# A change to a kernel

A Trainium2 kernel in Tile for eight cores. Each change is traced through the code before it is run; then its result is given, and at the end why.

## The inputs

From the reference program:

~~~python
D_MODEL = 1024
BATCH = 1
SEQ = 512
DEPTH = 1
D_POOL = D_MODEL // 2
POOL_WINDOWS = (2, 4, 8, 16)
POOL_GROUP = D_POOL // len(POOL_WINDOWS)
D_GLA_V = D_MODEL // 2
GLA_HEADS = 4
GLA_DK = (D_GLA_V // 2) // GLA_HEADS
GLA_DV = D_GLA_V // GLA_HEADS
GLA_RANK = 16
GATE_NORM = 16.0
GLA_CHUNK = 64
D_IN = D_POOL + 2 * GLA_HEADS * GLA_DK + 2 * D_GLA_V + 2 * GLA_RANK
N_EXPERTS = 32
N_GROUPS = 4
EXPERTS_PER_GROUP = N_EXPERTS // N_GROUPS
TOP_K = 2
D_FF = 512
MOE_BLOCK = 512
EPS = 1e-6
kernel_name = "hybrid_pool_gla_groupmoe_adaln_encoder"
_drawn_inputs = setup_float32
def setup_float32(seed: int = 0) -> dict:
    key = jax.random.key(0)
    ks = jax.random.split(key, 20)
    f32 = jnp.float32
    nrm = lambda k, shape, scale: jax.random.normal(k, shape, f32) * scale
    L, D = DEPTH, D_MODEL
    return {
        "x": nrm(ks[0], (BATCH, SEQ, D), 1.0),
        "c": nrm(ks[1], (BATCH, D), 1.0),
        "w_mod": nrm(ks[2], (L, D, 6 * D), 0.5 * D ** -0.5),
        "b_mod": nrm(ks[3], (L, 6 * D), 0.02),
        "w_in": nrm(ks[4], (L, D, D_IN), D ** -0.5),
        "w_pool": nrm(ks[5], (L, len(POOL_WINDOWS), POOL_GROUP, POOL_GROUP), POOL_GROUP ** -0.5),
        "pool_scale": 1.0 + nrm(ks[6], (L, D_POOL), 0.02),
        "w_gk_up": nrm(ks[7], (L, 2, GLA_RANK, GLA_HEADS * GLA_DK), GLA_RANK ** -0.5),
        "b_gk": nrm(ks[8], (L, 2, GLA_HEADS * GLA_DK), 0.1),
        "gla_norm_g": 1.0 + nrm(ks[9], (L, GLA_DV), 0.02),
        "w_out": nrm(ks[10], (L, D, D), D ** -0.5),
        "w_router": nrm(ks[11], (D, N_EXPERTS), D ** -0.5),
        "b_router": nrm(ks[12], (N_EXPERTS,), 0.01),
        "w1": nrm(ks[13], (L, N_EXPERTS, D, D_FF), D ** -0.5),
        "w3": nrm(ks[14], (L, N_EXPERTS, D, D_FF), D ** -0.5),
        "w2": nrm(ks[15], (L, N_EXPERTS, D_FF, D), D_FF ** -0.5),
        "final_g": 1.0 + nrm(ks[16], (D,), 0.02),
    }
def setup_float32(seed=0):
    import zlib
    import numpy as np
    out = dict(_drawn_inputs(seed))
    spreads = {}
    factors = {'pool_scale': 5.452, 'b_gk': 4.255, 'gla_norm_g': 4.331, 'final_g': 2.869}
    for name, (base, spread) in spreads.items():
        noise = np.random.default_rng([zlib.crc32(name.encode()), seed]).standard_normal(out[name].shape)
        drawn = base * np.exp(spread * noise) if base else spread * noise
        out[name] = __import__('jax').numpy.asarray(drawn.astype(out[name].dtype))
    for name, factor in factors.items():
        out[name] = (out[name] * factor).astype(out[name].dtype)
    return out
def setup_inputs():
    return {k: jnp.asarray(v).astype(jnp.bfloat16) for k, v in setup_float32(0).items()}
~~~

## The kernel

This version passes the check below. Parts that the changes do not touch are left out, as marked.

~~~python
import numpy as np
import concourse.bass as bass
from concourse import mybir
from concourse.kernels.custom_comms.operand import get_peer_info
from concourse.libnrt import PhysicalAddress
from concourse.replica_groups import logical_to_physical_core_id
A8 = ("core_a", "core_b", "hbm")
G8 = [list(range(8))]
bf = mybir.dt.bfloat16
f32 = mybir.dt.float32
i32 = mybir.dt.int32
u32 = mybir.dt.uint32
AF = mybir.ActivationFunctionType
OP = mybir.AluOpType
AX = mybir.AxisListType
CAP = 64
EPS = 1e-6
def input_shard_spec():
    return {
        "c": (None, A8),
        "w_mod": (None, A8, None),
        "w1": (None, A8, None, None),
        "w3": (None, A8, None, None),
        "w2": (None, A8, None, None),
    }
def _np_bf16(a):
    return np.asarray(a, dtype=np.float32).astype(mybir.dt.np(bf))
CONST = {}
def _const_table():
    cols = []
    off = 0
    def add(name, a):
        nonlocal off
        full = np.zeros((128, a.shape[1]), np.float32)
        full[: a.shape[0]] = a
        CONST[name] = (off, a.shape[1])
        cols.append(full)
        off += a.shape[1]
    p = np.arange(128)
    add("ident", np.eye(128))
    add("maskU", (p[:, None] <= p[None, :]) * 1.0)
    add("tri", ((p[:64, None] < (p[None, :] % 64)) * 1.0))
    sel = np.zeros((128, 32))
    for R in range(8):
        for i in range(16):
            sel[R * 16 + i, (R % 2) * 16 + i] = 1
    add("sel", sel)
    add("pair", ((p[:, None] % 64) == (p[None, :] % 64)) * 1.0)
    add("slots", np.tile(np.arange(1, CAP + 1)[None], (128, 1)))
    uj = np.zeros((128, 56))
    for e in range(4):
        for t in range(7):
            uj[:, e * 7 + t] = CAP * (t + 1)
            uj[:, 28 + e * 7 + t] = e
    add("uj", uj)
    add("io32", np.tile(np.arange(32)[None], (128, 1)))
    add("iog", np.tile((np.arange(32) // 8)[None], (128, 1)))
    return np.concatenate(cols, 1)
def _sel_table():
    out = np.zeros((32, 2176), np.float32)
    for v in range(4):
        for jj in range(4):
            o = (v * 4 + jj) * 128
            out[v * 8 + jj, o:o + 64] = 1
            out[v * 8 + 4 + jj, o + 64:o + 128] = 1
    out[0, 2048:2112] = 1
    out[1, 2112:2176] = 1
    return out
MCOLS = 770
def _core_table():
    out = np.zeros((8, 128, MCOLS), np.float32)
    for r in range(8):
        h, s = r // 2, r % 2
        w = (2, 4, 8, 16)[h]
        t = np.arange(256) + 256 * s
        lo = np.clip(t - w // 2, 0, 511)
        hi = np.clip(t - w // 2 + w - 1, 0, 511)
        cnt = (hi - lo + 1).astype(np.float32)
        def blk(src):
            m = ((src[:, None] >= lo[None]) & (src[:, None] <= hi[None])) / cnt[None]
            return m - (src[:, None] == t[None])
        out[r, :, 0:256] = blk(256 * s + np.arange(128))
        out[r, :, 256:512] = blk(256 * s + 128 + np.arange(128))
        out[r, :8, 512:768] = blk(256 - 8 * s + np.arange(8))
        out[r, :64, 768] = s
        out[r, 64:, 768] = 1 - s
        out[r, :64, 769] = 0
        out[r, 64:, 769] = 1
    return out.reshape(8 * 128, MCOLS)
def kernel(tc, ins, outs):
    nc = tc.nc
    V, S, P, T, SY = nc.vector, nc.scalar, nc.gpsimd, nc.tensor, nc.sync
    ctab_np = _const_table()
    NCOL = ctab_np.shape[1]
    ctab = nc.inline_tensor(_np_bf16(ctab_np), name="ctab")
    ctab2 = nc.inline_tensor(_np_bf16(_sel_table()), name="ctab2")
    mtab = nc.inline_tensor(_np_bf16(_core_table()), name="mtab")
    import contextlib
    with contextlib.ExitStack() as st:
        pp = st.enter_context(tc.psum_pool(name="ps", bufs=8))
        pool = st.enter_context(tc.sbuf_pool(name="sb", bufs=1))
        cnt = [0]
        early = contextlib.ExitStack()
        cur = [early.enter_context(tc.sbuf_pool(name="early", bufs=1))]
        MAIN = {"ct", "idf", "ones", "pairf", "epst", "wrf", "rbb", "iouf", "onesf", "wz", "x1", "fgb", "brb", "xo", "wrg", "hTf"}
        def sb(shape, dt, name):
            keep = name in MAIN or name[:3] in ("vec", "w1_", "w3_", "w2_")
            return (pool if keep else cur[0]).tile(shape, dt, name=name)
        def ps(shape=(128, 512), dt=f32):
            cnt[0] += 1
            return pp.tile(list(shape), dt, name=f"ps{cnt[0]}", tag="b")
        x = ins["x"][0]
        pid_s = SY.partition_id()
        hs = SY.snap(pid_s // 2)
        ss_ = SY.snap(pid_s % 2)
        pid_p = P.partition_id()
        hp = P.snap(pid_p // 2)
        cs = sb([128, 1], bf, "cs")
        SY.dma_start(out=cs[:], in_=ins["c"].rearrange("a b -> b a"))
        wm = sb([128, 6144], bf, "wm")
        wmod = ins["w_mod"][0]
        SY.dma_start(out=wm[:, 0:2048], in_=wmod[:, 0:2048])
        ct = sb([128, NCOL], bf, "ct")
        SY.dma_start(out=ct[:, 0:128], in_=ctab[:, 0:128])
        def C(name, rows=128):
            o, n = CONST[name]
            return ct[0:rows, o:o + n]
        xh = sb([128, 2, 1024], bf, "xh")
        for t in range(2):
            SY.dma_start(out=xh[:, t], in_=x[bass.ds(ss_ * 256 + t * 128, 128), :])
        xl = sb([8, 1024], bf, "xl")
        SY.dma_start(out=xl[:], in_=x[bass.ds(256 - ss_ * 8, 8), :])
        bm = sb([48, 128], bf, "bm")
        SY.dma_start(out=bm[:], in_=ins["b_mod"][0].rearrange("(j p) -> j p", p=128))
        win = ins["w_in"][0].rearrange("(k p) n -> p k n", p=128)
        wr_ = sb([128, 8, 32], bf, "wr_")
        SY.dma_start(out=wr_[:], in_=win[:, :, 2048:2080])
        wkk = sb([128, 8, 128], bf, "wkk")
        SY.dma_start(out=wkk[:, :, 0:64], in_=win[:, :, bass.ds(hs * 64 + 768, 64)])
        wgk = sb([32, 128], bf, "wgk")
        P.memset(wgk[:], 0.0)
        gk = ins["w_gk_up"][0]
        P.dma_start(out=wgk[0:16, 0:64], in_=gk[0][:, bass.ds(hp * 64, 64)])
        P.dma_start(out=wgk[16:32, 64:128], in_=gk[1][:, bass.ds(hp * 64, 64)])
        bgk = sb([128, 1], bf, "bgk")
        bg = ins["b_gk"][0].unsqueeze(2)
        for d_ in range(2):
            P.dma_start(out=bgk[d_ * 64:d_ * 64 + 64], in_=bg[d_][bass.ds(hp * 64, 64)])
        wqq = sb([128, 8, 128], bf, "wqq")
        SY.dma_start(out=wqq[:, :, 0:64], in_=win[:, :, bass.ds(hs * 64 + 512, 64)])
        wvu = sb([128, 8, 256], bf, "wvu")
        SY.dma_start(out=wvu[:, :, 0:128], in_=win[:, :, bass.ds(hs * 128 + 1024, 128)])
        SY.dma_start(out=wvu[:, :, 128:256], in_=win[:, :, bass.ds(hs * 128, 128)])
        SY.dma_start(out=ct[:, 128:NCOL], in_=ctab[:, 128:NCOL])
        wg = sb([128, 8, 128], bf, "wg")
        SY.dma_start(out=wg[:], in_=win[:, :, bass.ds(hs * 128 + 1536, 128)])
        mt = sb([128, MCOLS], bf, "mt")
        SY.dma_start(out=mt[:], in_=mtab[bass.ds(pid_s * 128, 128), :])
        wpl = sb([128, 128], bf, "wpl")
        SY.dma_start(out=wpl[:], in_=ins["w_pool"][0][bass.ds(hs, 1)].rearrange("a c d -> (a c) d"))
        ng = sb([128, 1], bf, "ng")
        P.dma_start(out=ng[:], in_=ins["gla_norm_g"].rearrange("a b -> b a"))
        psc = sb([128, 1], bf, "psc")
        P.dma_start(out=psc[:], in_=ins["pool_scale"].rearrange("a b -> b a")[bass.ds(hp * 128, 128)])
        for q in range(4):
            SY.dma_start(out=wm[:, 2048 + q * 1024:3072 + q * 1024], in_=wmod[:, 2048 + q * 1024:3072 + q * 1024])
        ct2 = sb([32, 2176], bf, "ct2")
        SY.dma_start(out=ct2[:], in_=ctab2[:, :])
        fgl = sb([2, 512], bf, "fgl")
        P.dma_start(out=fgl[:], in_=ins["final_g"].rearrange("(e f) -> e f", e=2))
        brt = sb([1, 32], bf, "brt")
        P.dma_start(out=brt[:], in_=ins["b_router"].rearrange("(a e) -> a e", a=1))
        wo = sb([128, 2, 1024], bf, "wo")
        for j in range(2):
            SY.dma_start(out=wo[:, j], in_=ins["w_out"][0][bass.ds(hs * 128 + j * 512, 128), :])
        xo = sb([128, 512], bf, "xo")
        xv = x.rearrange("(s t S i) (e f) -> e S t s i f", s=2, t=2, S=8, e=2)
        for dh in range(2):
            for t in range(2):
                SY.dma_start(out=xo[dh * 64 + t * 32:dh * 64 + t * 32 + 32, :],
                             in_=xv[dh][bass.ds(pid_s, 1)][:, t].rearrange("S s i f -> (S s) i f"))
        wrt = sb([128, 8, 32], bf, "wrt")
        SY.dma_start(out=wrt[:], in_=ins["w_router"].rearrange("(k p) e -> p k e", p=128))
        W1 = sb([128, 4, 8, 512], bf, "w1_")
        W3 = sb([128, 4, 8, 512], bf, "w3_")
        W2 = sb([128, 4, 4, 1024], bf, "w2_")
        w1 = [W1[:, e] for e in range(4)]
        w3 = [W3[:, e] for e in range(4)]
        w2 = [W2[:, e] for e in range(4)]
        pieces = []
        for pr in range(2):
            for e in (2 * pr, 2 * pr + 1):
                for k in range(8):
                    pieces.append((w1[e][:, k], ins["w1"][0, e][k * 128:(k + 1) * 128, :]))
                for k in range(8):
                    pieces.append((w3[e][:, k], ins["w3"][0, e][k * 128:(k + 1) * 128, :]))
            for f in range(4):
                for e in (2 * pr, 2 * pr + 1):
                    for hf in range(2):
                        cs_ = slice(hf * 512, (hf + 1) * 512)
                        pieces.append((w2[e][:, f, cs_], ins["w2"][0, e][f * 128:(f + 1) * 128, cs_]))
        def bulk(n, gate=None):
            last = None
            for _ in range(min(n, len(pieces))):
                d_, s_ = pieces.pop(0)
                if last is None:
                    if gate is not None:
                        P.tensor_copy(out=d_[0:1, 0:1], in_=gate)
                    last = SY.dma_start(out=d_, in_=s_)
                else:
                    with tc.issue_after(last.ins if hasattr(last, "ins") else last):
                        last = SY.dma_start(out=d_, in_=s_)
        idn = C("ident")
        idf = sb([128, 128], f32, "idf")
        P.tensor_copy(out=idf[:], in_=idn)
        maskU = C("maskU")
        P.tensor_copy(out=wkk[:, :, 64:128], in_=wkk[:, :, 0:64])
        P.tensor_copy(out=wqq[:, :, 64:128], in_=wqq[:, :, 0:64])
        maskL = sb([128, 128], bf, "maskL")
        P.tensor_scalar(out=maskL[:], in0=maskU, scalar1=-1.0, scalar2=1.0, op0=OP.mult, op1=OP.add)
        ones = sb([128, 128], bf, "ones")
        P.memset(ones[:], 1.0)
        epst = sb([128, 1], f32, "epst")
        P.memset(epst[:], EPS)
        pairf = sb([128, 128], f32, "pairf")
        P.tensor_copy(out=pairf[:], in_=C("pair"))
        bgf = sb([128, 2], f32, "bgf")
        P.tensor_scalar(out=bgf[:, 0:1], in0=bgk[:], scalar1=-1.0, scalar2=None, op0=OP.mult)
        ngf = sb([128, 2], f32, "ngf")
        P.tensor_scalar(out=ngf[:, 0:1], in0=ng[:], scalar1=1.0, scalar2=None, op0=OP.mult)
        P.tensor_copy(out=ngf[:, 1:2], in_=psc[:])
        mkf = sb([128, 2], f32, "mkf")
        P.tensor_copy(out=mkf[:], in_=mt[:, 768:770])
        onesf = sb([128, 256], f32, "onesf")
        P.memset(onesf[:], 1.0)
        wrf = sb([128, 8, 32], f32, "wrf")
        P.tensor_copy(out=wrf[:], in_=wrt[:])
        def inst(i):
            return i.ins if hasattr(i, "ins") else i
        def rsqrt_mean(dst, ssum, n):
            r = dst.shape[0]
            q = S.activation(out=dst, in_=ssum, func=AF.Sqrt, scale=1.0 / n, bias=epst[0:r, :])
            V.reciprocal(out=dst, in_=dst)
            return q
        iouf = sb([128, 64], f32, "iouf")
        P.tensor_copy(out=iouf[:, 0:32], in_=C("io32"))
        P.tensor_copy(out=iouf[:, 32:64], in_=C("iog"))
        wz = sb([128, 512], bf, "wz")
        V.memset(wz[:], 0.0)
        pwz = ps()
        def warm(n, src):
            for _ in range(n):
                T.matmul(pwz[:], wz[:, 0:128], src, start=True, stop=True)
        def sigmoid_exp(dst, src, tmp, scale=-1.0):
            S.activation(out=tmp, in_=src, func=AF.Exp, scale=scale)
            V.tensor_scalar(out=tmp, in0=tmp, scalar1=1.0, scalar2=None, op0=OP.add)
            V.reciprocal(out=dst, in_=tmp)
        cf = sb([128, 4], f32, "cf")
        spd = sb([128, 1], f32, "spd")
        ch = sb([128, 2], bf, "ch")
        sigmoid_exp(cf[:, 1:2], cs[:], cf[:, 0:1])
        V.tensor_tensor(out=cf[:, 2:3], in0=cf[:, 1:2], in1=cs[:], op=OP.mult)
        S.activation(out=spd[:], in_=cf[:, 0:1], func=AF.Sqrt)
        V.tensor_copy(out=ch[:, 0:1], in_=cf[:, 2:3])
        V.tensor_tensor(out=cf[:, 3:4], in0=cf[:, 2:3], in1=ch[:, 0:1], op=OP.subtract)
        V.tensor_copy(out=ch[:, 1:2], in_=cf[:, 3:4])
        modc = sb([128, 48], f32, "modc")
        def exchange(*items):
            with tc.collective(replica_groups=G8, shared_outs=[o for o, _, _ in items], sems=len(items)) as cc:
                incs = [cc.remote_dma_broadcast_einops(o, i, remote_sem=q, **kw) for (o, i, kw), q in zip(items, cc.sems)]
                for (o, _, _), q, n in zip(items, cc.sems, incs):
                    cc.wait_inc(q, n, acquire=[o])
        AG = {"repeat": "R p f -> S p R f"}
        A2A = {"rearrange": "R P S F -> S P R F"}
        def mod_part(j0, j1, nm):
            n = j1 - j0
            pm = ps([128, n, 2])
            for j in range(n):
                T.matmul(pm[:, j], wm[:, (j0 + j) * 128:(j0 + j + 1) * 128], ch[:], start=True, stop=True)
            mp = sb([128, n, 2], f32, nm + "p")
            V.tensor_copy(out=mp[:], in_=pm[:])
            mq = sb([128, n], f32, nm + "q")
            V.tensor_tensor(out=mq[:], in0=mp[:, :, 0], in1=mp[:, :, 1], op=OP.add)
            mg = sb([128, 8, n], f32, nm + "g")
            return mg, mq
        def mod_fin(j0, j1, mg, eng):
            if eng is V:
                V.tensor_reduce(out=modc[:, j0:j1], in_=mg[:].rearrange("p r j -> p j r"), axis=AX.X, op=OP.add)
                V.tensor_tensor(out=modc[:, j0:j1], in0=modc[:, j0:j1], in1=bmt[:, j0:j1], op=OP.add)
            else:
                n = j1 - j0
                eng.tensor_tensor(out=mg[:, 0:4], in0=mg[:, 0:4], in1=mg[:, 4:8], op=OP.add)
                eng.tensor_tensor(out=mg[:, 0:2], in0=mg[:, 0:2], in1=mg[:, 2:4], op=OP.add)
                eng.tensor_tensor(out=mg[:, 0], in0=mg[:, 0], in1=mg[:, 1], op=OP.add)
                eng.tensor_tensor(out=modc[:, j0:j1], in0=mg[:, 0], in1=bmt[:, j0:j1], op=OP.add)
        mga, mqa = mod_part(0, 16, "ma")
        exchange((mga[:], mqa[:], AG))
        warm(5, wm[:, 0:512])
        pbm = ps([128, 48], bf)
        T.transpose(pbm[:], bm[:], idn[0:48, 0:48])
        bmt = sb([128, 48], f32, "bmt")
        V.tensor_copy(out=bmt[:], in_=pbm[:])
        V.tensor_scalar(out=bmt[:, 8:16], in0=bmt[:, 8:16], scalar1=1.0, scalar2=None, op0=OP.add)
        V.tensor_scalar(out=bmt[:, 32:40], in0=bmt[:, 32:40], scalar1=1.0, scalar2=None, op0=OP.add)
        warm(5, xh[:, 1, 0:512])
        ssq = sb([128, 4], f32, "ssq")
        P.memset(ssq[:], 1.0)
        xn = sb([128, 2, 1024], bf, "xn")
        xnl = sb([8, 1024], bf, "xnl")
        S.activation(out=xn[:, 0], in_=xh[:, 0], func=AF.Square, accum_out=ssq[:, 0:1])
        V.scalar_tensor_tensor(out=xn[:, 1], in0=xh[:, 1], scalar=1.0, in1=xh[:, 1], op0=OP.mult, op1=OP.mult, accum_out=ssq[:, 1:2])
        S.activation(out=xnl[:], in_=xl[:], func=AF.Square, accum_out=ssq[0:8, 2:3])
        rst = sb([128, 4], f32, "rst")
        rst_q = rsqrt_mean(rst[:, 0:3], ssq[:, 0:3], 1024)
        with tc.issue_after(inst(rst_q)):
            S.activation(out=spd[:], in_=cf[:, 0:1], func=AF.Softplus)
        for t in range(2):
            V.tensor_scalar(out=xn[:, t], in0=xh[:, t], scalar1=rst[:, t:t + 1], scalar2=None, op0=OP.mult)
        V.tensor_scalar(out=xnl[:], in0=xl[:], scalar1=rst[0:8, 2:3], scalar2=None, op0=OP.mult)
        mod_fin(0, 16, mga, V)
        hT = sb([128, 8, 264], bf, "hT")
        for k in range(8):
            pt = ps([128, 264], bf)
            for t in range(2):
                T.transpose(pt[:, t * 128:(t + 1) * 128], xn[:, t, k * 128:(k + 1) * 128], idn)
            T.transpose(pt[:, 256:264], xnl[:, k * 128:(k + 1) * 128], idn[0:8, 0:8])
            if k % 2 == 0:
                V.tensor_scalar(out=hT[:, k], in0=pt[:], scalar1=modc[:, 8 + k:9 + k], scalar2=modc[:, k:k + 1], op0=OP.mult, op1=OP.add)
            else:
                S.activation(out=hT[:, k], in_=pt[:], func=AF.Identity, scale=modc[:, 8 + k:9 + k], bias=modc[:, k:k + 1])
        pr_ = ps([32, 256])
        for k in range(8):
            T.matmul(pr_[:], wr_[:, k], hT[:, k, 0:256], start=k == 0, stop=k == 7)
        rT = sb([32, 256], bf, "rT")
        V.tensor_copy(out=rT[:], in_=pr_[:])
        pre = ps([128, 256])
        T.matmul(pre[:], wgk[:], rT[:], start=True, stop=True)
        def zgrp(w, n=256):
            t_ = ps([128, n])
            for k in range(8):
                T.matmul(t_[:], w[:, k], hT[:, k, 0:n], start=k == 0, stop=k == 7)
            return t_
        pk = zgrp(wkk)
        pq = zgrp(wqq)
        vb = sb([128, 2, 128], bf, "vb")
        ub = sb([128, 2, 128], bf, "ub")
        def vu(t):
            t_ = ps([128, 256])
            for k in range(8):
                T.matmul(t_[:], hT[:, k, t * 128:(t + 1) * 128], wvu[:, k], start=k == 0, stop=k == 7)
            S.copy(out=vb[:, t], in_=t_[:, 0:128])
            V.tensor_copy(out=ub[:, t], in_=t_[:, 128:256])
        vu(0)
        L = sb([128, 256], f32, "L")
        S.activation(out=L[:], in_=pre[:], func=AF.Softplus, scale=-1.0, bias=bgf[:, 0:1])
        tanhd = sb([128, 1], f32, "tanhd")
        S.activation(out=tanhd[:], in_=L[:, 0:1], func=AF.Exp, scale=-1.0)
        E = sb([128, 256], f32, "E")
        V.tensor_tensor_scan(out=E[:], data0=onesf[:], data1=L[:], initial=0.0, op0=OP.mult, op1=OP.subtract)
        av = sb([128, 8], f32, "av")
        P.memset(av[:], 0.0)
        P.tensor_copy(out=av[0:64, 0:1], in_=E[0:64, 255:256])
        V.scalar_tensor_tensor(out=E[64:128], in0=L[64:128], scalar=-1.0, in1=E[64:128], op0=OP.mult, op1=OP.subtract)
        P.tensor_tensor(out=av[64:128, 1:2], in0=E[64:128, 255:256], in1=L[64:128, 255:256], op=OP.add)
        cen = sb([128, 4], f32, "cen")
        Ecol = E[:].rearrange("p (n i) -> p n i", n=2)[:, :, 63]
        V.tensor_scalar(out=cen[:, 0:2], in0=Ecol, scalar1=1.0 / 16, scalar2=None, op0=OP.mult)
        V.tensor_scalar(out=cen[:, 2:4], in0=Ecol, scalar1=-1.0 / 16, scalar2=None, op0=OP.mult)
        eq = sb([128, 2, 128], f32, "eq")
        ek = sb([128, 2, 128], f32, "ek")
        for n in range(2):
            S.activation(out=ek[:, n], in_=E[:, 128 * n:128 * n + 128], func=AF.Exp, scale=-1.0 / 16, bias=cen[:, n:n + 1])
        for n in range(2):
            S.activation(out=eq[:, n], in_=E[:, 128 * n:128 * n + 128], func=AF.Exp, scale=1.0 / 16, bias=cen[:, 2 + n:3 + n])
        ar = sb([128, 8], f32, "ar")
        sc16 = sb([128, 2], f32, "sc16")
        P.tensor_scalar(out=sc16[:], in0=av[:, 0:2], scalar1=1.0 / 16, scalar2=None, op0=OP.mult)
        P.tensor_scalar(out=ar[:, 0:2], in0=cen[:, 2:4], scalar1=sc16[:, 0:1], scalar2=None, op0=OP.add)
        P.tensor_scalar(out=ar[:, 2:4], in0=cen[:, 0:2], scalar1=sc16[:, 1:2], scalar2=None, op0=OP.subtract)
        P.tensor_tensor(out=ar[0:64, 4:5], in0=cen[0:64, 1:2], in1=cen[0:64, 0:1], op=OP.subtract)
        P.tensor_tensor(out=ar[64:128, 4:5], in0=cen[64:128, 0:1], in1=cen[64:128, 1:2], op=OP.subtract)
        ea = sb([128, 8], f32, "ea")
        S.activation(out=ea[:, 0:5], in_=ar[:, 0:5], func=AF.Exp)
        P.tensor_scalar(out=ea[:, 2:4], in0=ea[:, 2:4], scalar1=mkf[:, 0:1], scalar2=None, op0=OP.mult)
        P.tensor_tensor(out=ea[:, 5:6], in0=ea[:, 4:5], in1=mkf[:, 1:2], op=OP.mult)
        P.tensor_tensor(out=ea[:, 6:7], in0=ea[:, 4:5], in1=ea[:, 5:6], op=OP.subtract)
        qe = sb([128, 2, 128], bf, "qe")
        ke = sb([128, 2, 128], bf, "ke")
        V.tensor_tensor(out=ke[:], in0=pk[:].rearrange("p (n i) -> p n i", n=2), in1=ek[:], op=OP.mult)
        V.scalar_tensor_tensor(out=qe[:], in0=pq[:].rearrange("p (n i) -> p n i", n=2), scalar=0.125, in1=eq[:], op0=OP.mult, op1=OP.mult)
        pkt = ps([128, 2, 128], bf)
        for n in range(2):
            T.transpose(pkt[:, n], ke[:, n], idn)
        kt = sb([128, 2, 128], bf, "kt")
        V.tensor_copy(out=kt[:], in_=pkt[:])
        vu(1)
        pup = ps([128, 2, 128])
        for n in range(2):
            T.matmul(pup[:, n], kt[:, n], vb[:, n], start=True, stop=True)
        g0 = sb([128, 128], f32, "g0")
        gs = sb([128, 128], bf, "gs")
        V.tensor_scalar(out=g0[:], in0=pup[:, 0], scalar1=ea[:, 0:1], scalar2=None, op0=OP.mult)
        V.scalar_tensor_tensor(out=gs[:], in0=pup[:, 1], scalar=ea[:, 1:2], in1=g0[:], op0=OP.mult, op1=OP.add)
        gall = sb([128, 8, 128], bf, "gall")
        paf = ps([128, 2, 128])
        pab = ps([128, 2, 128])
        for n in range(2):
            T.matmul(paf[:, n], ke[0:64, n], qe[0:64, n], start=True, stop=True)
            T.matmul(pab[:, n], ke[64:128, n], qe[64:128, n], start=True, stop=True)
        mgb, mqb = mod_part(16, 48, "mb")
        exchange((gall[:], gs[:], AG), (mgb[:], mqb[:], AG))
        bulk(22, mqb[0:1, 0:1])
        pu = ps([8, 128])
        for k in range(8):
            T.matmul(pu[:], hT[:, k, 256:264], wvu[:, k, 128:256], start=k == 0, stop=k == 7)
        uh = sb([8, 128], bf, "uh")
        V.tensor_copy(out=uh[:], in_=pu[:])
        pg = zgrp(wg)
        Tn = sb([128, 2, 128], f32, "Tn")
        V.tensor_scalar(out=Tn[:, 0], in0=pup[:, 1], scalar1=ea[:, 5:6], scalar2=None, op0=OP.mult)
        V.tensor_scalar(out=Tn[:, 1], in0=pup[:, 0], scalar1=ea[:, 6:7], scalar2=None, op0=OP.mult)
        af_ = sb([128, 2, 128], bf, "af_")
        ab_ = sb([128, 2, 128], bf, "ab_")
        for n in range(2):
            V.tensor_tensor(out=af_[:, n], in0=paf[:, n], in1=maskU, op=OP.mult)
            V.tensor_tensor(out=ab_[:, n], in0=pab[:, n], in1=maskL[:], op=OP.mult)
        sg = sb([128, 256], f32, "sg")
        sg_i = S.activation(out=sg[:], in_=pg[:], func=AF.Sigmoid)
        with tc.issue_after(inst(sg_i)):
            spd_i = S.activation(out=spd[:], in_=cf[:, 0:1], func=AF.Sqrt)
        V.tensor_tensor(out=sg[:], in0=sg[:], in1=pg[:], op=OP.mult)
        po = ps([128, 2, 128])
        for n in range(2):
            T.matmul(po[:, n], vb[:, n], af_[:, n], start=n == 0, stop=False)
            po_a = T.matmul(po[:, n], vb[:, n], ab_[:, n], start=False, stop=False)
        pf = ps()
        T.matmul(pf[:], ct2[0:2, 2048:2176], fgl[:], start=True, stop=True)
        pxt = ps([128, 4, 128], bf)
        for jj in range(4):
            T.transpose(pxt[:, jj], xo[:, jj * 128:(jj + 1) * 128], idn)
        pbr = ps([128, 32])
        T.matmul(pbr[:], ones[0:1, :], brt[:], start=True, stop=True)
        brb = sb([128, 32], f32, "brb")
        with tc.issue_after(inst(spd_i)):
            S.copy(out=brb[:], in_=pbr[:])
        fgb = sb([128, 512], f32, "fgb")
        with tc.issue_after(inst(spd_i)):
            S.copy(out=fgb[:], in_=pf[:])
        ppl = ps([128, 256])
        T.matmul(ppl[:], ub[:, 0], mt[:, 0:256], start=True, stop=False)
        T.matmul(ppl[:], ub[:, 1], mt[:, 256:512], start=False, stop=False)
        T.matmul(ppl[:], uh[:], mt[0:8, 512:768], start=False, stop=True)
        plT = sb([128, 256], bf, "plT")
        with tc.issue_after(inst(spd_i)):
            S.copy(out=plT[:], in_=ppl[:])
        pyp = ps([128, 256])
        T.matmul(pyp[:], wpl[:], plT[:], start=True, stop=True)
        yp = sb([128, 256], f32, "yp")
        S.activation(out=yp[:], in_=pyp[:], func=AF.Identity, scale=ngf[:, 1:2])
        mod_fin(16, 48, mgb, V)
        pmt = ps([32, 128])
        T.transpose(pmt[:], modc[:, 16:48], idf[:])
        mhi = sb([32, 128], bf, "mhi")
        xoTf = sb([128, 4, 128], f32, "xoTf")
        S.copy(out=xoTf[:], in_=pxt[:])
        pid_v = V.partition_id()
        prt = V.snap((pid_v + 1) % 2 + (pid_v // 2) * 2)
        sin = sb([128, 2, 128], bf, "sin")
        gp = gall[:, bass.ds(prt, 1), :].rearrange("p a f -> p (a f)")
        for n in range(2):
            sin_i = V.scalar_tensor_tensor(out=sin[:, n], in0=gp, scalar=ea[:, 2 + n:3 + n], in1=Tn[:, n], op0=OP.mult, op1=OP.add)
        for n in range(2):
            po_i = T.matmul(po[:, n], sin[:, n], qe[:, n], start=False, stop=n == 1)
        sq = sb([128, 256], bf, "sq")
        sq_i = S.activation(out=sq[:], in_=po[:].rearrange("p n i -> p (n i)"), func=AF.Square)
        yg = sb([128, 256], bf, "yg")
        yg_i = V.scalar_tensor_tensor(out=yg[:], in0=po[:].rearrange("p n i -> p (n i)"), scalar=ngf[:, 0:1], in1=sg[:], op0=OP.mult, op1=OP.mult)
# ... lines 478 to 481 left out
        S.copy(out=rb1[:], in_=prb[:])
        with tc.issue_after(inst(sq_i)):
            S.copy(out=mhi[:], in_=pmt[:])
        pss = ps([128, 256])
# ... lines 486 to 497 left out
        pms = [[None, None], [None, None]]
        with tc.issue_after(inst(pss_i)):
            for t in range(2):
                for c_ in range(2):
# ... lines 502 to 520 left out
        def mkvec(v):
            pv = ps()
            for jj in range(4):
                o = (v * 4 + jj) * 128
                T.matmul(pv[:, jj * 128:(jj + 1) * 128], ct2[:, o:o + 128], mhi[:], start=True, stop=True)
            vt = sb([128, 512], f32, f"vec{v}")
            S.copy(out=vt[:], in_=pv[:])
            return vt
        g1b = mkvec(0)
        sc2b = mkvec(2)
# ... lines 531 to 533 left out
        P.tensor_tensor(out=wrs[:], in0=wrf[:], in1=modc[:, 32:40].unsqueeze(2).broadcast_to([128, 8, 32]), op=OP.mult)
        P.tensor_tensor(out=wrg[:], in0=wrs[:], in1=modc[:, 16:24].unsqueeze(2).broadcast_to([128, 8, 32]), op=OP.mult)
        plg = ps([128, 32])
        def logits(lhs, rhs, first):
            for c_ in range(2):
                for k in range(8):
                    i_ = T.matmul(plg[c_ * 64:(c_ + 1) * 64], lhs(k), rhs[:, k], start=first and k == 0, stop=not first and k == 7)
            return i_
        lg_i = logits(lambda k: xoTf[:, k % 4, (k // 4) * 64:(k // 4) * 64 + 64], wrs, True)
        pmx = ps()
# ... lines 544 to 571 left out
        r2_q = rsqrt_mean(r2, pt_[:], 1024)
        with tc.issue_after(inst(s1_i)):
            g2b = mkvec(3)
        zl = sb([128, 32], f32, "zl")
# ... lines 576 to 578 left out
        H = sb([128, 8, 512], bf, "H")
        jnk1 = sb([128, 2], f32, "jnk1")
        with tc.issue_after(inst(r2_q)):
            S.activation(out=jnk1[:, 1:2], in_=r2, func=AF.Sigmoid)
        with tc.issue_after(inst(plg_i)):
            warm(8, h2b[:])
        sg_ = sb([128, 32], f32, "sg_")
# ... lines 586 to 612 left out
        gpay_i = V.scalar_tensor_tensor(out=gpay[:].rearrange("p s e -> p (s e)"), in0=sg_[:], scalar=1.0, in1=oh[:], op0=OP.mult, op1=OP.mult, accum_out=gsu[:, 0:1])
        gpay_i = gpay_i.ins if hasattr(gpay_i, "ins") else gpay_i
        GR = sb([128, 8, 4], f32, "GR")
        exchange((H[:], h2b[:], AG), (GR[:], gpay[:], A2A))
# ... lines 617 to 620 left out
        A = sb([128, 8, 4], bf, "A")
# ... lines 622 to 627 left out
        for R in range(8):
            ptt_i = T.matmul(ptt[:], ones[0:64, :], A[0:64, R], start=R == 0, stop=R == 7)
        with tc.issue_after(inst(ptt_i)):
            warm(2, h2b[:])
        rk = sb([128, 8, 4], f32, "rk")
# ... lines 633 to 636 left out
        NJ = 28
# ... lines 638 to 640 left out
        def unit_list():
            F = sb([128, NJ], f32, "F")
            V.tensor_tensor(out=F[:].rearrange("p (e t) -> p e t", t=7), in0=ne[:].unsqueeze(2).broadcast_to([128, 4, 7]),
                            in1=uj[:, 0:NJ].rearrange("p (e t) -> p e t", t=7), op=OP.is_gt)
            Fs = sb([128, NJ], f32, "Fs")
            V.tensor_tensor_scan(out=Fs[:], data0=onesf[:, 0:NJ], data1=F[:], initial=0.0, op0=OP.mult, op1=OP.add)
            nui = sb([128, 1], i32, "nui")
            V.tensor_scalar(out=nui[:], in0=Fs[:, NJ - 1:NJ], scalar1=1.0, scalar2=None, op0=OP.max)
            return F, Fs, nui
        def unit_place(F, Fs, cn, sfx):
            su = late.tile([128, 3, NJ], f32, name="su" + sfx)
            V.scalar_tensor_tensor(out=su[:, 0], in0=Fs[:], scalar=cn, in1=F[:], op0=OP.is_equal, op1=OP.mult)
            V.tensor_tensor(out=su[:, 1:3], in0=su[:, 0].unsqueeze(1).broadcast_to([128, 2, NJ]), in1=uj.rearrange("p (a j) -> p a j", a=2), op=OP.mult)
            bs = late.tile([128, 2], f32, name="bs" + sfx)
            V.tensor_reduce(out=bs[:], in_=su[:, 1:3], axis=AX.X, op=OP.add)
            eu_i = late.tile([128, 1], i32, name="eu_i" + sfx)
            V.tensor_copy(out=eu_i[:], in_=bs[:, 1:2])
            selE = late.tile([128, 4], f32, name="selE" + sfx)
            V.tensor_reduce(out=selE[:], in_=su[:, 0].rearrange("p (e t) -> p e t", t=7), axis=AX.X, op=OP.add)
            tU = late.tile([128, 2, 8, 4], f32, name="tU" + sfx)
# ... lines 661 to 663 left out
            rU = late.tile([128, 2, 8], f32, name="rU" + sfx)
            V.tensor_reduce(out=rU[:], in_=tU[:], axis=AX.X, op=OP.add)
            V.tensor_scalar(out=rU[:, 0], in0=rU[:, 0], scalar1=bs[:, 0:1], scalar2=None, op0=OP.subtract)
            PmU = late.tile([128, 8, CAP], bf, name="PmU" + sfx)
            V.tensor_tensor(out=PmU[:], in0=C("slots").unsqueeze(1).broadcast_to([128, 8, CAP]),
                            in1=rU[:, 0].unsqueeze(2).broadcast_to([128, 8, CAP]), op=OP.is_equal)
            PgU = late.tile([64, 8, CAP], bf, name="PgU" + sfx)
            P.tensor_tensor(out=PgU[:], in0=PmU[0:64], in1=rU[0:64, 1].unsqueeze(2).broadcast_to([64, 8, CAP]), op=OP.mult)
            return PmU, PgU, eu_i
        def unit_gather(PmU, sfx):
            XU = late.tile([128, 8, CAP], bf, name="XU" + sfx)
            pux = [ps([128, 4, CAP]) for _ in range(2)]
            for jj in range(4):
                for R in range(8):
                    for dh in range(2):
                        q = slice(dh * 64, dh * 64 + 64)
                        T.matmul(pux[dh][:, jj], H[q, R, jj * 128:(jj + 1) * 128], PmU[q, R], start=R == 0, stop=R == 7)
            S.copy(out=XU[:, 0:4], in_=pux[0][:])
            V.tensor_copy(out=XU[:, 4:8], in_=pux[1][:])
            return XU
        def unit_expert(eu_i):
            return nc.values_load(eu_i[0:1, 0:1], engines=[mybir.EngineType.PE], min_val=0, max_val=3)
        def unit_up(XU, eu, sfx):
            pus = []
            for W in (W1, W3):
                pu_ = ps([64, 512])
                for k in range(8):
                    T.matmul(pu_[:], XU[:, k], W[:, bass.ds(eu, 1), k].rearrange("p a c -> p (a c)"), start=k == 0, stop=k == 7)
                pus.append(pu_)
            hsU = late.tile([64, 512], f32, name="hsU" + sfx)
            S.activation(out=hsU[:], in_=pus[0][:], func=AF.Silu)
            hdU = late.tile([64, 512], bf, name="hdU" + sfx)
            V.tensor_tensor(out=hdU[:], in0=pus[1][:], in1=hsU[:], op=OP.mult)
            return hdU
        def unit_down(eu, hdU, PgU, sfx, hT=None):
            if hT is None:
# ... lines 700 to 702 left out
                hTU = late.tile([128, 4, CAP], bf, name="hTU" + sfx)
                V.tensor_copy(out=hTU[:], in_=phu[:])
            else:
                hTU = hT[:, :, 0:64]
            pcu = ps([64, 8, CAP], bf)
            for R in range(8):
                T.transpose(pcu[:, R], PgU[:, R], idn[0:64, 0:64])
            if sfx == "a":
                CTU, YU = CTUz, YUz
            else:
                CTU = late.tile([64, 8, CAP], bf, name="CTU" + sfx)
                YU = late.tile([64, 1024], bf, name="YU" + sfx)
            S.copy(out=CTU[0:64], in_=pcu[:])
            for c_ in range(2):
                pyu = ps([64, 512])
                for f in range(4):
                    T.matmul(pyu[:], hTU[:, f], W2[:, bass.ds(eu, 1), f, c_ * 512:(c_ + 1) * 512].rearrange("p a c -> p (a c)"), start=f == 0, stop=f == 3)
                if c_ == 0:
                    S.copy(out=YU[0:64, 0:512], in_=pyu[:])
                else:
                    V.tensor_copy(out=YU[0:64, 512:1024], in_=pyu[:])
            return CTU, YU
        slots = C("slots")
        Pm = late.tile([128, 8, 4, CAP], bf, name="Pm", tag="Pm")
        Pg = late.tile([128, 8, 4, CAP], bf, name="Pg", tag="Pg")
        XT = late.tile([128, 8, 4, CAP], bf, name="XT", tag="XT")
# ... lines 729 to 737 left out
        for pr in range(2):
            ec = slice(pr * 128, pr * 128 + 128)
            for dh in range(2):
                for j2 in range(2):
                    o_ = XTv[:, dh * 4 + j2 * 2:dh * 4 + j2 * 2 + 2, ec]
                    if j2 == 0:
                        xt_last = V.tensor_copy(out=o_, in_=pgx[dh][j2][:, :, ec])
                    else:
                        S.copy(out=o_, in_=pgx[dh][j2][:, :, ec])
        CTUz = late.tile([128, 8, CAP], bf, name="CTUz", tag="CTUz")
        YUz = late.tile([128, 1024], bf, name="YUz", tag="YUz")
        P.memset(CTUz[64:128], 0.0)
        P.memset(YUz[64:128], 0.0)
        for R in range(8):
            Pg_i = P.tensor_tensor(out=Pg[0:64, R], in0=Pm[0:64, R], in1=GR[0:64, R].unsqueeze(2).broadcast_to([64, 4, CAP]), op=OP.mult)
        with tc.issue_after(inst(Pg_i)):
            P.memset(accx[:], 0.0)
        cn = sb([128, 1], f32, "cn")
        P.memset(cn[:], 1.0)
        with tc.issue_after(xt_last.ins if hasattr(xt_last, "ins") else xt_last):
            F, Fs, nui = unit_list()
            PmU, PgU, eu_i = unit_place(F, Fs, cn[:], "a")
        def ffn13(e):
            p1 = ps([128, 4, CAP])
            p3 = ps([128, 4, CAP])
            for wz_, pz in ((w1[e], p1), (w3[e], p3)):
                for f in range(4):
                    for k in range(8):
                        T.matmul(pz[:, f], wz_[:, k, f * 128:(f + 1) * 128], XT[:, k, e], start=k == 0, stop=k == 7)
            hs_ = late.tile([128, 4, CAP], f32, name=f"hs{e}", tag="hs", bufs=2)
            S.activation(out=hs_[:], in_=p1[:], func=AF.Silu)
            hd = late.tile([128, 4, CAP], bf, name=f"hd{e}", tag="hd", bufs=4)
            V.tensor_tensor(out=hd[:], in0=p3[:], in1=hs_[:], op=OP.mult)
            return hd
        Y = late.tile([128, 2, 1024], bf, name="Y", tag="Y")
        def ffn2(pr, hids):
            for c_ in range(2):
                py = ps()
                for f in range(4):
                    for q in range(2):
                        T.matmul(py[q * 64:q * 64 + 64], hids[q][:, f], w2[2 * pr + q][:, f, c_ * 512:(c_ + 1) * 512], start=f == 0, stop=f == 3)
                if c_ == 0:
                    S.copy(out=Y[:, pr, 0:512], in_=py[:])
                else:
                    V.tensor_copy(out=Y[:, pr, 512:1024], in_=py[:])
        def pair_up(XU, eu):
            pus = []
            for W in (W1, W3):
                pu_ = ps()
                for k in range(8):
                    T.matmul(pu_[0:64], XU[:, k], W[:, bass.ds(eu, 1), k].rearrange("p a c -> p (a c)"), start=k == 0, stop=k == 7)
                    T.matmul(pu_[64:128], XT[:, k, 3], W[:, 3, k], start=k == 0, stop=k == 7)
                pus.append(pu_)
            hsU = late.tile([128, 512], f32, name="hsP")
            hdU = late.tile([128, 512], bf, name="hdP")
            S.activation(out=hsU[:], in_=pus[0][:], func=AF.Silu)
            V.tensor_tensor(out=hdU[:], in0=pus[1][:], in1=hsU[:], op=OP.mult)
            return hdU
        def pair_hT(hdU):
            phu = ps([128, 4, 128], bf)
            for f in range(4):
                T.transpose(phu[:, f], hdU[:, f * 128:(f + 1) * 128], idn)
            hTP = late.tile([128, 4, 128], bf, name="hTP")
            V.tensor_copy(out=hTP[:], in_=phu[:])
            return hTP
        h0 = ffn13(0)
        h1 = ffn13(1)
        h2_ = ffn13(2)
        XU = unit_gather(PmU, "a")
# ... lines 807 to 810 left out
        CT = late.tile([128, 2, 8, 64], bf, name="CT", tag="CT")
# ... lines 812 to 817 left out
        with tc.If(npr > 1):
            with tc.For_i(1, npr, 1):
                V.tensor_scalar(out=cn[:], in0=cn[:], scalar1=1.0, scalar2=None, op0=OP.add)
                PmL, PgL, euL = unit_place(F, Fs, cn[:], "b")
                XL = unit_gather(PmL, "b")
                euR = unit_expert(euL)
                hdL = unit_up(XL, euR, "b")
                CL, YL = unit_down(euR, hdL, PgL, "b")
# ... lines 826 to 830 left out
        CTU, YU = unit_down(eu, None, PgU, "a", hTP)
# ... lines 832 to 872 left out
        V.tensor_copy(out=fall[:, 0], in_=fo[:])
        with tc.collective(replica_groups=G8, shared_outs=[fall[:, 1:8]], sems=1) as cc:
            (recv,) = cc.sems
            for arm in tc.SwitchCoreId([mybir.EngineType.Pool], n=128):
                r = int(arm.logical) % 8
                base = int(arm.logical) - r
                def peer(src, dst):
                    a_ = PhysicalAddress.from_phys(logical_to_physical_core_id(src), node_id=arm.pa.node_id)
                    b_ = PhysicalAddress.from_phys(logical_to_physical_core_id(dst), node_id=arm.pa.node_id)
                    return get_peer_info(a_, b_)
                if r:
                    to = peer(base + r, base)
                    cc.remote_dma(fall[:, r], fo[:], remote_sem=recv, pid=to.peer_pid, routing_id=to.peer_routing_id, dma_engine_mask=to.peer_dma_mask)
                else:
                    cc.wait_entry_barrier(synchronizes=[fall[:, 1:8]])
                    total = sum(bin(peer(base + q, base).peer_dma_mask).count("1") for q in range(1, 8))
                    cc.wait_inc(recv, total, acquire=[fall[:, 1:8]])
        ov = outs[0][0].rearrange("(s t S i) (e f) -> e t s i S f", s=2, t=2, S=8, e=2)
        for dh in range(2):
            for t in range(2):
                for s_ in range(2):
                    o = dh * 64 + t * 32 + s_ * 16
                    (SY if s_ else S).dma_start(out=ov[dh, t, s_], in_=fall[o:o + 16])
~~~

## The check

Each version is built for the chip and then run in the instruction-level simulator with its race detector on. The run must end, and the outputs must be finite and agree with the reference within bounds. A version can fail by a data race, a semaphore race, a deadlock, NaN or inf, wrong values, a read of memory that it has not written, or a refusal by the build. The simulator fills memory that was never written with NaN and refuses most reads of bytes that still belong to an earlier tile. Tile gives a tile its slot at its first write; tiles of one tag take their slots in the order in which the code first writes them, while other ready work may be reordered; a deadlock over slots is found when the kernel is built.

## Change 1, to the kernel above

~~~diff
--- before.py
+++ after.py
@@ -140,12 +140,8 @@
         wgk = sb([32, 128], bf, "wgk")
         P.memset(wgk[:], 0.0)
         gk = ins["w_gk_up"][0]
-        P.dma_start(out=wgk[0:16, 0:64], in_=gk[0][:, bass.ds(hp * 64, 64)])
-        P.dma_start(out=wgk[16:32, 64:128], in_=gk[1][:, bass.ds(hp * 64, 64)])
         bgk = sb([128, 1], bf, "bgk")
         bg = ins["b_gk"][0].unsqueeze(2)
-        for d_ in range(2):
-            P.dma_start(out=bgk[d_ * 64:d_ * 64 + 64], in_=bg[d_][bass.ds(hp * 64, 64)])
         wqq = sb([128, 8, 128], bf, "wqq")
         SY.dma_start(out=wqq[:, :, 0:64], in_=win[:, :, bass.ds(hs * 64 + 512, 64)])
         wvu = sb([128, 8, 256], bf, "wvu")
@@ -159,17 +155,15 @@
         wpl = sb([128, 128], bf, "wpl")
         SY.dma_start(out=wpl[:], in_=ins["w_pool"][0][bass.ds(hs, 1)].rearrange("a c d -> (a c) d"))
         ng = sb([128, 1], bf, "ng")
-        P.dma_start(out=ng[:], in_=ins["gla_norm_g"].rearrange("a b -> b a"))
         psc = sb([128, 1], bf, "psc")
-        P.dma_start(out=psc[:], in_=ins["pool_scale"].rearrange("a b -> b a")[bass.ds(hp * 128, 128)])
         for q in range(4):
             SY.dma_start(out=wm[:, 2048 + q * 1024:3072 + q * 1024], in_=wmod[:, 2048 + q * 1024:3072 + q * 1024])
         ct2 = sb([32, 2176], bf, "ct2")
         SY.dma_start(out=ct2[:], in_=ctab2[:, :])
         fgl = sb([2, 512], bf, "fgl")
-        P.dma_start(out=fgl[:], in_=ins["final_g"].rearrange("(e f) -> e f", e=2))
         brt = sb([1, 32], bf, "brt")
-        P.dma_start(out=brt[:], in_=ins["b_router"].rearrange("(a e) -> a e", a=1))
+        SY.dma_start(out=fgl[:], in_=ins["final_g"].rearrange("(e f) -> e f", e=2))
+        SY.dma_start(out=brt[:], in_=ins["b_router"].rearrange("(a e) -> a e", a=1))
         wo = sb([128, 2, 1024], bf, "wo")
         for j in range(2):
             SY.dma_start(out=wo[:, j], in_=ins["w_out"][0][bass.ds(hs * 128 + j * 512, 128), :])
@@ -210,6 +204,8 @@
                 else:
                     with tc.issue_after(last.ins if hasattr(last, "ins") else last):
                         last = SY.dma_start(out=d_, in_=s_)
+        def inst(i):
+            return i.ins if hasattr(i, "ins") else i
         idn = C("ident")
         idf = sb([128, 128], f32, "idf")
         P.tensor_copy(out=idf[:], in_=idn)
@@ -224,6 +220,15 @@
         P.memset(epst[:], EPS)
         pairf = sb([128, 128], f32, "pairf")
         P.tensor_copy(out=pairf[:], in_=C("pair"))
+        ssq = sb([128, 4], f32, "ssq")
+        ssq_i = P.memset(ssq[:], 1.0)
+        with tc.issue_after(inst(ssq_i)):
+            P.dma_start(out=wgk[0:16, 0:64], in_=gk[0][:, bass.ds(hp * 64, 64)])
+            P.dma_start(out=wgk[16:32, 64:128], in_=gk[1][:, bass.ds(hp * 64, 64)])
+            for d_ in range(2):
+                P.dma_start(out=bgk[d_ * 64:d_ * 64 + 64], in_=bg[d_][bass.ds(hp * 64, 64)])
+            P.dma_start(out=ng[:], in_=ins["gla_norm_g"].rearrange("a b -> b a"))
+            P.dma_start(out=psc[:], in_=ins["pool_scale"].rearrange("a b -> b a")[bass.ds(hp * 128, 128)])
         bgf = sb([128, 2], f32, "bgf")
         P.tensor_scalar(out=bgf[:, 0:1], in0=bgk[:], scalar1=-1.0, scalar2=None, op0=OP.mult)
         ngf = sb([128, 2], f32, "ngf")
@@ -235,8 +240,6 @@
         P.memset(onesf[:], 1.0)
         wrf = sb([128, 8, 32], f32, "wrf")
         P.tensor_copy(out=wrf[:], in_=wrt[:])
-        def inst(i):
-            return i.ins if hasattr(i, "ins") else i
         def rsqrt_mean(dst, ssum, n):
             r = dst.shape[0]
             q = S.activation(out=dst, in_=ssum, func=AF.Sqrt, scale=1.0 / n, bias=epst[0:r, :])
@@ -303,8 +306,6 @@
         V.tensor_scalar(out=bmt[:, 8:16], in0=bmt[:, 8:16], scalar1=1.0, scalar2=None, op0=OP.add)
         V.tensor_scalar(out=bmt[:, 32:40], in0=bmt[:, 32:40], scalar1=1.0, scalar2=None, op0=OP.add)
         warm(5, xh[:, 1, 0:512])
-        ssq = sb([128, 4], f32, "ssq")
-        P.memset(ssq[:], 1.0)
         xn = sb([128, 2, 1024], bf, "xn")
         xnl = sb([8, 1024], bf, "xnl")
         S.activation(out=xn[:, 0], in_=xh[:, 0], func=AF.Square, accum_out=ssq[:, 0:1])
~~~

### Trace

1. The hunks, in the diff's order.
 - Hunk 1 removes four Pool loads: two into `wgk` ([32,128] bf16) and two into `bgk` ([128,1]). The allocations, `P.memset(wgk[:], 0.0)`, `gk` and `bg` stay.
 - Hunk 2 removes the Pool loads of `ng` and `psc`. It moves the loads of `fgl` ([2,512]) and `brt` ([1,32]) from `P` to `SY`.
 - Hunk 3 defines `inst` before `idn = C("ident")`.
 - Hunk 4 allocates `ssq` [128,4] f32 after `pairf` and memsets it on Pool. It issues the six removed loads inside `tc.issue_after(inst(ssq_i))`.
 - Hunk 5 removes the old definition of `inst`.
 - Hunk 6 removes the old allocation and memset of `ssq`.
 - No PSUM tile, pool tag or handwritten semaphore is touched.

2. Are all six removed loads present again? `wgk[0:16, 0:64]` and `wgk[16:32, 64:128]` come from `gk[0]` and `gk[1]`. `bgk[0:64]` and `bgk[64:128]` come from `d_` = 0 and 1. `ng[:]` and `psc[:]` follow. Sources, slices and the 64- and 128-element steps match the old text. For core 7, `hp` = 3: the columns are 192 to 255 of 256, the `b_gk` rows 192 to 255 of 256, and the `pool_scale` rows 384 to 511 of 512. All are in bounds.

3. Do the names used in the moved block still mean the same? Between the old and new places the code assigns `wqq`, `wvu`, `wg`, `mt`, `wpl`, `xo`, `xv`, `W1` to `W2`, `w1` to `w2`, `pieces`, `idn`, `idf`, `maskU`, `maskL`, `ones`, `epst` and `pairf`. Its loops bind `q`, `j`, `dh`, `t`, `pr`, `e`, `k`, `f`, `hf` and `cs_`. None of these is `gk`, `bg`, `hp`, `ng`, `psc`, `wgk` or `bgk`. `hp = P.snap(pid_p // 2)` is a snapped Pool value, and the loads remain on Pool. The printed code has no handwritten Pool register write in between, so the address is the same.

4. Who writes each moved tile before its first read in program order?
 - `bgk`: both loads stand above `P.tensor_scalar(out=bgf[:, 0:1], in0=bgk[:], ...)`. The halves cover all 128 rows.
 - `ng` and `psc`: their loads stand above the two writes of `ngf`, which come right after `bgf`.
 - `wgk`: its reader is `T.matmul(pre[:], wgk[:], rT[:], ...)`, far below.
 No reader of these four stands between the old place and the new one; the Pool copies there read `idn`, `wkk`, `wqq`, `maskU` and `C("pair")`. The read-after-write edges therefore exist, since dependencies are recorded as instructions are traced.

5. Does the memset of `wgk` still precede its loads? The memset covers [32,128], and the two loads overwrite the diagonal blocks. Issue order on Pool would not be enough between an engine write and a DMA write. The framework tracks write-after-write and generates the wait, whatever extra edge is added. The NoSync edge to `ssq_i` is an additional ordering edge and does not stand in for the data edge to the `wgk` memset. If the scheduler placed the `wgk` memset after the `ssq` memset, the loads would still wait for it. The two blocks are disjoint, rows 0–15 by columns 0–63 and rows 16–31 by columns 64–127, so the absence of order between DMAs does no harm. The off-diagonal blocks keep 0.0.

6. Can the new edges close a cycle? `ssq_i` is a memset of a fresh tile and has no data input. Each load in the block gets an edge from it, and nothing in those loads feeds `ssq_i`. Pool's queue is in order, so a predecessor that blocks would hold the loads: `P.tensor_copy(out=pairf[:], in_=C("pair"))` needs `ct[:, 128:NCOL]`, and the `wkk` and `wqq` copies need their SY loads. Those SY loads read only inputs and inline tables, and write fresh tiles. They wait for nothing on Pool.

7. Does the Pool delay reach across cores? The first `exchange` sends `mqa`, made from `wm` and `ch`, which come from SY loads and work on Vector, Scalar and TensorE. Pool work placed ahead of it waits on local loads only, among them `mt` for `mkf`, `wrt` for `wrf`, and the six loads. No wait ahead of the first exchange depends on a peer, so each core reaches it. Delay is possible, a circular wait is not.

8. Are `fgl` and `brt` legal on `SY`? The destinations are bf16, and `setup_inputs` casts every input to bf16, so there is no cast. There is no accumulate and no transpose either. The Trainium skill's "DMA: Bandwidth & Descriptors" ties only cast and accumulate to the Pool queue and lets plain loads issue from SP. `final_g` has 1024 elements, as 2 × 512; `b_router` has 32, as 1 × 32. The descriptor counts are tiny against the 65,535 per engine. The readers are `T.matmul(pf[:], ct2[0:2, 2048:2176], fgl[:], ...)` and `T.matmul(pbr[:], ones[0:1, :], brt[:], ...)`, both much later. Both tiles are allocated on the lines just above the loads. Closed.

9. Could the SY loads sit behind something gated? The first gated SY work is `bulk(22, mqb[0:1, 0:1])`. Its Pool copy writes one element of a weight tile, and the load then waits for that copy. `fgl` and `brt` do not depend on any of this. Even if reordered behind a bulk piece, `mqb` comes from `mod_part(16, 48, ...)`, which needs neither `fgl` nor `brt`. No circular wait arises.

10. `ssq` now has its first write earlier. The accumulator outputs are `ssq[:, 0:1]` on Scalar, `ssq[:, 1:2]` on Vector and `ssq[0:8, 2:3]` on Scalar, all traced after the memset, so they follow it through a tracked write-after-write edge. Rows 8 to 127 of column 2 keep 1.0, so `rsqrt_mean(rst[:, 0:3], ssq[:, 0:3], 1024)` reads only written bytes. No other printed line between the new and old places writes `ssq`. The second `ssq` allocation is gone, so there are not two tiles of that name.

11. Does the pool or the space change? "ssq" is not in `MAIN`, so it goes to `cur[0]`. At both places the printed code has `cur[0]` as the early pool. The tile takes 16 bytes per partition in either version, and no new tile appears.

12. Is `inst` defined before each use? The new definition precedes `inst(ssq_i)`, and the later uses (`rst_q`, `sg_i`, `spd_i` and others) see the same function. The removed copy leaves no gap. `issue_after` receives the instruction in the same form as at those uses.

13. Weighing. The lines left out lie far below and take the same tiles with the same contents; none decides this change. No fault was found in races, waits, contents, bounds or legality. The riskiest access is the late write of `wgk` and `bgk` by Pool DMAs. It is closed by program order above `P.tensor_scalar(out=bgf[:, 0:1], in0=bgk[:], ...)` and `T.matmul(pre[:], wgk[:], ...)`, together with the tracked edge to `P.memset(wgk[:], 0.0)`. The forecast is that the version passes, with changed timing only.

Verdict before the run: it passes the check (chance of passing: 95 in 100).

### Result

The version passed the check.

## Why change 1 passed

A near version read memory that it had not written, or went out of bounds:

~~~text
concourse.bass_interp.WorkerFailure: Worker process crashed during simulation: 1 (exit code 1), 2 (exit code 1), 3 (exit code 1), 4 (exit code 1), 5 (exit code 1), 6 (exit code 1), 7 (exit code 1), 8 (exit code 1)
Worker 1 raised RuntimeError: Attempt to read data for sbuf tensor bgk_126 (id: 15) accessed memory that's uninitialized
(The other workers' errors are in this exception's `raised`, and on stderr.)
~~~

From that version to this one (the hunks that bear on the fault; 4 others are left out):

~~~diff
--- before.py
+++ after.py
@@ -217,4 +221,13 @@
         pairf = sb([128, 128], f32, "pairf")
         P.tensor_copy(out=pairf[:], in_=C("pair"))
+        ssq = sb([128, 4], f32, "ssq")
+        ssq_i = P.memset(ssq[:], 1.0)
+        with tc.issue_after(inst(ssq_i)):
+            P.dma_start(out=wgk[0:16, 0:64], in_=gk[0][:, bass.ds(hp * 64, 64)])
+            P.dma_start(out=wgk[16:32, 64:128], in_=gk[1][:, bass.ds(hp * 64, 64)])
+            for d_ in range(2):
+                P.dma_start(out=bgk[d_ * 64:d_ * 64 + 64], in_=bg[d_][bass.ds(hp * 64, 64)])
+            P.dma_start(out=ng[:], in_=ins["gla_norm_g"].rearrange("a b -> b a"))
+            P.dma_start(out=psc[:], in_=ins["pool_scale"].rearrange("a b -> b a")[bass.ds(hp * 128, 128)])
         bgf = sb([128, 2], f32, "bgf")
         P.tensor_scalar(out=bgf[:, 0:1], in0=bgk[:], scalar1=-1.0, scalar2=None, op0=OP.mult)
@@ -290,13 +299,4 @@
         mga, mqa = mod_part(0, 16, "ma")
         exchange((mga[:], mqa[:], AG))
-        with tc.issue_after(inst(ssq_i)):
-            P.dma_start(out=wgk[0:16, 0:64], in_=gk[0][:, bass.ds(hp * 64, 64)])
-            P.dma_start(out=wgk[16:32, 64:128], in_=gk[1][:, bass.ds(hp * 64, 64)])
-            for d_ in range(2):
-                P.dma_start(out=bgk[d_ * 64:d_ * 64 + 64], in_=bg[d_][bass.ds(hp * 64, 64)])
-            P.dma_start(out=ng[:], in_=ins["gla_norm_g"].rearrange("a b -> b a"))
-            P.dma_start(out=psc[:], in_=ins["pool_scale"].rearrange("a b -> b a")[bass.ds(hp * 128, 128)])
-            P.dma_start(out=fgl[:], in_=ins["final_g"].rearrange("(e f) -> e f", e=2))
-            P.dma_start(out=brt[:], in_=ins["b_router"].rearrange("(a e) -> a e", a=1))
         warm(5, wm[:, 0:512])
         pbm = ps([128, 48], bf)
~~~

The place that could most easily have broken is program order between the moved loads and their first readers. Tile records dependencies as instructions are traced, so a read gets an edge only from a write that stands above it. The first reader of `bgk` is `P.tensor_scalar(out=bgf[:, 0:1], in0=bgk[:], ...)`; `ngf` reads `ng` and `psc` right after it. In this version the `tc.issue_after(inst(ssq_i))` block, with `P.dma_start(out=bgk[d_ * 64:d_ * 64 + 64], ...)`, stands above `bgf`, after the `ssq` memset that had to move up with it.

The near version has the same six loads, together with those of `fgl` and `brt`, in the same kind of block, but below `exchange((mga[:], mqa[:], AG))`, long after `bgf` and `ngf` are traced. There the read of `bgk` has no earlier writer to wait for, and the message says exactly that: "sbuf tensor bgk_126 ... accessed memory that's uninitialized". `issue_after` adds only an ordering edge behind `ssq_i`; it cannot turn a later write into the source of an earlier read.

`wgk`, `fgl` and `brt` were not exposed in this way: their matmuls are printed below both places. The rule that a read follows only writes traced before it comes from Tile's access tracking; the message confirms the missing write.

On a chip. No chip run of this version is shown, and a pass in the simulator leaves that open.

The trace in hindsight. The forecast was right. Step 4 decided it: it puts both `bgk` loads above the `bgf` read, and the `ng` and `psc` loads above `ngf`, which is the order the near version breaks. Its count of rows, two halves of 64 for 128, holds. Step 3 supports it: no name the moved loads use is rebound in between, although its list of the names assigned there is incomplete (`ct2`, `fgl`, `brt`, `wo` and `wrt`, among others, are missing). Step 5 rightly keeps the data edge to the `wgk` memset apart from the added ordering edge. The result settles the doubts of steps 6, 7 and 9 over a circular wait, for the build and the simulator. Step 11's 16 bytes per partition is the size of the data; Tile pads an SBUF slot to 32 bytes per partition, the same in both versions. No step that the verdict rests on is false. Step 13 set the left-out lines aside and did not rest on them.

To carry over. When DMA loads are moved down in a Tile kernel to delay their issue, check that each still stands above the first instruction that reads its tile, small Pool conversions included; an `issue_after` edge orders the issue but supplies no missing write.
